# A change to a kernel

A Trainium2 kernel in raw Bass. Each change is traced through the code before it is run; then its result is given, and at the end why.

## The inputs

From the reference program:

~~~python
D_MODEL = 1024
BATCH = 1
SEQ = 512
DEPTH = 1
GRID_W = 64
CTX_LEN = 256
HEAD_DIM = 64
NA_WIDTH = D_MODEL // 2
NA_HEADS = NA_WIDTH // HEAD_DIM
NA_WIN_ROWS = 8
NA_WIN_COLS = 16
LRU_WIDTH = D_MODEL - NA_WIDTH
LRU_BLOCKS = 8
LRU_BLOCK = LRU_WIDTH // LRU_BLOCKS
CONV_W = 4
CONV_LEFT = (CONV_W - 1) // 2
LRU_C = 8.0
MIX_WIDTH = NA_WIDTH + LRU_WIDTH
IN_COLS = 3 * NA_WIDTH + 2 * LRU_WIDTH
SPLITS = (NA_WIDTH, 2 * NA_WIDTH, 3 * NA_WIDTH, 3 * NA_WIDTH + LRU_WIDTH)
N_EXPERTS = 16
N_GROUPS = 4
EXPERTS_PER_GROUP = N_EXPERTS // N_GROUPS
TOP_K = 2
EXPERT_FF = D_MODEL // 2
N_MOD = 6
ATTN_SCALE = HEAD_DIM ** -0.5
EPS = 1e-6
NEG_INF = -1e30
kernel_name = "hybrid_natten_rglru_groupmoe_dit"
~~~

The reference program's inputs, by name, type and shape:

~~~text
x: float32 [1, 512, 1024]
c: float32 [1, 1024]
ctx: float32 [1, 256, 1024]
c_ctx: float32 [1024]
w_mod: float32 [1, 1024, 6144]
b_mod: float32 [1, 6144]
norm_mix: float32 [1, 1024]
norm_ffn: float32 [1, 1024]
w_in: float32 [1, 1024, 2560]
w_out: float32 [1, 1024, 1024]
q_gain: float32 [1, 64]
k_gain: float32 [1, 64]
na_bias: float32 [1, 8, 15, 31]
conv_w: float32 [1, 4, 512]
conv_b: float32 [1, 512]
lru_w_r: float32 [1, 2, 8, 64, 64]
lru_b_r: float32 [1, 2, 512]
lru_w_i: float32 [1, 2, 8, 64, 64]
lru_b_i: float32 [1, 2, 512]
lru_lambda: float32 [1, 2, 512]
router_w: float32 [1024, 16]
router_b: float32 [16]
exp_w1: float32 [1, 16, 1024, 512]
exp_w3: float32 [1, 16, 1024, 512]
exp_w2: float32 [1, 16, 512, 1024]
~~~

## The kernel

This version passes the check below. Parts that the changes do not touch are left out, as marked.

~~~python
import concourse.bass as bass
from concourse import mybir
from contextlib import ExitStack
F32 = mybir.dt.float32
F32R = mybir.dt.float32r
I32 = mybir.dt.int32
U32 = mybir.dt.uint32
ALU = mybir.AluOpType
ACT = mybir.ActivationFunctionType
AX = mybir.AxisListType
P = 128
D = 1024
KD = D // P
T = 512
C = 256
NT = T // P
NC = C // P
GW = 64
GR = T // GW
# ... lines 20 to 22 left out
KW = 16
# ... lines 24 to 26 left out
NE = 16
NG = 4
EG = NE // NG
# ... lines 30 to 32 left out
KC = 2 * KW
# ... lines 34 to 39 left out
R = 32
CB = P // R
QD = D // CB
MAXT = 60
ORDER = [EG * (i % NG) + i // NG for i in range(NE)]
TRASH = T * CB
# ... lines 46 to 48 left out
C_BMOD, C_NMIX, C_NFFN, C_CW, C_CB, C_BR, C_BI, C_LAM, C_C, C_CC, C_QG, C_KG, NCOL = (
    0, 48, 56, 64, 80, 84, 92, 100, 108, 116, 124, 125, 126)
def build(nc, x, c, ctx_in, c_ctx, w_mod, b_mod, norm_mix, norm_ffn, w_in, w_out, q_gain, k_gain, na_bias,
# ... lines 52 to 59 left out
    with ctx:
        def sb(name, shape, dt=F32):
            return ctx.enter_context(nc.sbuf_tensor(name, shape, dt))
        def sem(name):
            return ctx.enter_context(nc.semaphore(name))
        def placed(name, words, shape):
            tensor = sb(name, shape)
            return tensor, nc.sbuf_base - 4 * words
        ring, ring_at = placed("ring", NSLOT * CH, [P, NSLOT, CH])
        pre, pre_at = placed("pre", 22560, [P, 22560])
        hx, hx_at = placed("hx", 6144, [P, 6144])
        mix, mix_at = placed("mix", 2 * MW * T, [P, 2 * MW, T])
        gax = sb("gax", [P, D])
        gfx = sb("gfx", [P, D])
        acct = sb("acct", [P, 512])
        ident = sb("ident", [P, P])
        ones = sb("ones", [P, P])
        col = sb("col", [P, NCOL])
        cs = sb("cs", [P, KD, 2])
        mod1 = sb("mod1", [P, 16, 2])
        a1 = sb("a1", [P, KD, 2])
        ab2 = sb("ab2", [P, 2, KD])
        lam = sb("lam", [P, 6, 8])
        half_b = sb("half_b", [P, 16])
        small = sb("small", [P, 64])
        rsum = sb("rsum", [P, 3, 32])
        mx = sb("mx", [P, 3, 4])
        rw = sb("rw", [P, KD, NE])
        rb = sb("rb", [P, NE])
        epsc = sb("epsc", [P, 1])
        pts = [acct[:, :], pre[:, 21504:21504 + 512]]
        xs = pre[:, 0:6144].rearrange("p (j d) -> p j d", j=NT + NC)
        bm = pre[:, 0:6144].rearrange("p (v h k) -> p v h k", v=3, h=H)
        qT = pre[:, 6144:8192].rearrange("p (m t) -> p m t", m=MW)
        kT = pre[:, 8192:11264].rearrange("p (m t) -> p m t", m=MW)
        V = pre[:, 11264:15872].rearrange("p (j d) -> p j d", j=9)
        bias_raw = pre[:, 11264:11264 + H * BROW].rearrange("p (h k) -> p h k", h=H)
        gate_w = pre[:, 13568:15616].rearrange("p (g n) -> p g n", g=16)
        uc = pre[:, 15872:15872 + MW * 772].rearrange("p (m t) -> p m t", m=MW)
        LT0 = 15872 + MW * 772
        l_t, l_i, l_q, l_a = (pre[:, LT0 + 772 * n:LT0 + 772 * n + UO] for n in range(4))
        l_h = pre[:, LT0 + 772 * 4:LT0 + 772 * 4 + T]
        rows = pre[0:NCOL, LT0:LT0 + P]
        hxT = hx[:, :].rearrange("p (k t) -> p k t", k=KD)
        x2 = hx[:, 0:4096].rearrange("p (j d) -> p j d", j=NT)
        prob = hx[:, 4096:6144].rearrange("p (b k) -> p b k", b=4)
# ... lines 106 to 109 left out
        mod_row = pre[:, 6144:8192]
        mod3_acc = pre[:, 15872:15872 + 1024].rearrange("p (s n) -> p s n", s=2)
        cs_cols = pre[:, 8192:9216].rearrange("p (k n) -> p k n", k=KD)
        hsum = sb("hsum", [P, 2, 2, H])
        ytmp = pre[:, 15872:15872 + 512]
        sq_out = pre[:, 20480:20480 + D]
        xn = pre[:, 8192:12288].rearrange("p (b d) -> p b d", b=NT)
        h2T = pre[:, 13312:15360].rearrange("p (b k t) -> p b k t", b=2, k=KD)
        rt = pre[:, 12288:14336]
        xg = [pre[:, 20480:20736], hx[:, 4608:4864]]
        xrow = hx[:, 4864:5120]
        xm = pre[:, 20736:20992]
        hsT = pre[:, 20992:21248]
        esil = pre[:, 21248:21376]
        eact = pre[:, 21376:21504]
        eT = pre[:, 21504:21632]
        ysb = [pre[:, 21632:21888], pre[:, 21888:22144]]
        gfx4 = pre[:, 22144:22400]
        tri = sb("tri", [P, P])
        tok_id = sb("tok_id", [P, NT], I32)
        tok_f = sb("tok_f", [P, NT])
# ... lines 131 to 142 stand in the diff
        cur_g = [nc.alloc_sbuf_tensor_at(f"cur_g{par}", [P, 1], I32, offset=hx_at + 4 * (4096 + 208 + 8 * par))
                 for par in range(2)]
        cur_s = [nc.alloc_sbuf_tensor_at(f"cur_s{par}", [P, 1], I32, offset=hx_at + 4 * (4096 + 192 + 8 * par))
                 for par in range(2)]
        lane4 = sb("lane4", [P, 1])
        pad_i = nc.alloc_sbuf_tensor_at("pad_i", [P, 64], I32, offset=hx_at + 4 * 4320)
        pad_row = hx[:, 4384:4384 + 64]
        plan = sb("plan", [1, 3 * NE], I32)
        gatew = sb("gatew", [P, 2, NT])
        B = [ctx.enter_context(nc.psum_tensor(f"bank{i}", [P, 512], F32)) for i in range(8)]
        names = """pool_step slots_turned vz tr_ev2 xn_out1 rows_in ident_s consts_ready cols_ps cols_ready cs_ready
            ssq_ready srt_ready xn_ready tr_ps tr_ev mod_ps mod_ev mod3_summed rows2_ps cs_wide
            hx_ready lam_ready u_ps u_ev conv_done g_ps g_ev macc red_ps red_ev gbc_ps gbc_ev
            gate_ps gate_a gate_i gate_t gate_q lru_free lru_done kq_ps kq_sq kq_ss kq_rt kq_ev kq_t
# ... lines 157 to 165 stand in the diff
         red_ps, red_ev, gbc_ps, gbc_ev, gate_ps, gate_a, gate_i, gate_t, gate_q, lru_free, lru_done,
# ... lines 167 to 175 stand in the diff
        psem = [sem(f"mod_piece{i}") for i in range(2)]
        wsem = [sem(f"chunk_in{i}") for i in range(NSLOT)]
        csem = [sem(f"expert_chunk{i}") for i in range(11)]
        def cols(w, n0, n=512):
            return w[:, n0:n0 + n].rearrange("(k p) n -> p k n", p=P)
        wm, wi, wo = w_mod[0], w_in[0], w_out[0]
        GB = (0, 1)
        YB = (2, 7)
        RB = (3, 5)
        VB = (3, 0, 4, 3, 4, 3)
# ... lines 186 to 206 left out
        PW = 256
# ... lines 208 to 210 left out
        homes = [pre[:, 4 * CH:5 * CH], ring[:, 3, :], ring[:, 1, :], pre[:, 0:CH], pre[:, CH:2 * CH], ring[:, 0, :],
                 ring[:, 2, :], mixf, pre[:, 2 * CH:3 * CH], hx[:, 0:CH], pre[:, 3 * CH:4 * CH]]
# ... lines 213 to 228 left out
        SB = ((0, 1), (3, 4))
# ... lines 230 to 232 left out
        def _(sp):
            for j in range(NT):
                sp.dma_start(xs[:, j, :], x_cols[QC * j:QC * (j + 1)]).then_inc(xsem[j], 16)
            for j in range(NC):
                sp.dma_start(xs[:, NT + j, :], ctx_in[0, P * j:P * (j + 1), :]).then_inc(xsem[NT + j], 16)
            for r0, n, src in param_rows[5:]:
                sp.dma_start(pre[r0:r0 + n, LT0:LT0 + P], src).then_inc(rows_in, 16)
            def pieces(n0, n1):
                for n in range(n0, n1):
                    if n < 2:
                        sp.wait_ge(mod3_summed, 1)
                    else:
                        sp.wait_ge(macc, n - 1)
                    sp.dma_start(piece(n), cols(wm, 2 * D + PW * n, PW)).then_inc(psem[n % 2], 16)
            for i, (name, src, s_, free) in enumerate(stream):
# ... lines 248 to 251 left out
                if free:
                    sp.wait_ge(*free)
                sp.dma_start(ring[:, s_, :].rearrange("p (k n) -> p k n", k=KD), src).then_inc(wsem[s_], 16)
            pieces(12, NP)
            def fetch(n):
                e, part = n // 3, n % 3
                if part < 2:
                    for w, src in enumerate((exp_w1, exp_w3)):
                        sp.dma_start(chunk13(e, part)[:, :, w, :], src[0, ORDER[e], 512 * part:512 * (part + 1), :].rearrange(
                            "(k p) n -> p k n", p=P)).then_inc(csem[n % NH], 16)
                else:
                    sp.dma_start(chunk2(e), exp_w2[0, ORDER[e]].rearrange("(k p) n -> p k n", p=P)).then_inc(csem[n % NH], 16)
            sp.wait_ge(lru_done, MW)
            fetch(0)
            sp.wait_ge(macc, NP)
            fetch(1)
            sp.wait_ge(v_ps, NT + NC)
            fetch(2)
            sp.wait_ge(sc_max, 2 * NPAIR)
            sp.wait_ge(sc_ps, 2 * NPAIR)
            fetch(3)
            fetch(4)
            sp.wait_ge(y_ps, 2 * NT)
            for n in range(5, 8):
                fetch(n)
            sp.wait_ge(xn_out, 8 * NT + 16)
            sp.wait_ge(xn_out1, 8 * NT + 16)
            sp.wait_ge(h2_ps, 2 * NT)
# ... lines 280 to 286 stand in the diff
                e, part = (n - NH) // 3, (n - NH) % 3
                if part == 0 or n == NH:
                    after = sp.value_load(plan[0:1, NE + ORDER[e + 1]:NE + ORDER[e + 1] + 1], min_val=2, max_val=MAXT)
                sp.wait_ge(yt_ps if part == 2 else h_ps, after)
                fetch(n)
            half = sp.value_load(plan[0:1, 3 * NE - 1:3 * NE], min_val=NE - 2, max_val=MAXT // 2 - 2)
            added = sp.snap(16 * half + 32)
            for par in range(2):
                sp.wait_ge(y_in[par], added)
            for j in range(NT):
                sp.dma_start(out_cols[QC * j:QC * (j + 1)],
                             acc_dram[T * j:T * (j + 1), :].rearrange("(c r q) n -> c r (q n)", r=GR, q=CB)).then_inc(
                                 fin_out, 16)
            sp.wait_ge(fin_out, 16 * NT)
        @block.gpsimd
        def _(pool):
            g = nc.gpsimd
            link_n = [0]
            def link(ins):
                link_n[0] += 1
                ins.then_inc(pch, 1)
                pool.wait_ge(pch, link_n[0])
            link(g.memset(ident[:], 0.0))
            g.affine_select(out=ident[:], in_=ident[:], compare_op=ALU.not_equal, fill=1.0, base=0,
                            pattern=[[-1, P]], channel_multiplier=1).then_inc(ident_s, 1)
            g.memset(ones[:], 1.0).then_inc(consts_ready, 1)
            g.memset(epsc[:], EPS).then_inc(consts_ready, 1)
# ... lines 314 to 323 stand in the diff
            pool.wait_ge(gw_z, 3)
            g.dma_start(gax[0:1, :], b_mod[0:1, 2 * D:3 * D]).then_inc(misc_in, 16)
            g.dma_start(gfx[0:1, :], b_mod[0:1, 5 * D:6 * D]).then_inc(misc_in, 16)
            for d in range(2):
                for gi, w in enumerate((lru_w_r, lru_w_i)):
                    for q in range(2):
                        g.dma_start(pre[HD * q:HD * (q + 1), 13568:15616].rearrange(
                            "p (d g m n) -> p d g m n", d=2, g=2, m=MW)[:, d, gi, :, HD * q:HD * (q + 1)],
                            w[0, d].rearrange("(m q) k n -> q k m n", q=2)[q]).then_inc(gw_in, 16)
            tz = table.rearrange("(a b) -> a b", a=1)
# ... lines 334 to 341 left out
            g.dma_start(rw[:], router_w.rearrange("(k p) e -> p k e", p=P)).then_inc(rw_in, 16)
            g.dma_start(rb[:],
                        bass.AP(tensor=router_b.tensor, offset=0, ap=[[0, P], [1, NE]])).then_inc(rw_in, 16)
            pool.wait_ge(tab_in, 48)
            for h in range(H):
                g.dma_start(bias_raw[:, h, :], bass.AP(tensor=table.tensor, offset=PAD - QC + TR * TC * h,
# ... lines 348 to 350 left out
            for v, q0 in enumerate((0, QC, GW - QC)):
                k0 = (KCOL0[0], KCOL0[1], KCOL0[3])[v]
                off = QC + k0 - q0
                def view(h, j0, j1):
                    a = bias_raw[:, h, BROW - 1 - off - j0:BROW - off - j0]
                    return bass.AP(tensor=a.tensor, offset=a.offset, ap=[list(a.ap[0]), [-TC, GR], [-1, j1 - j0]])
                for h in range(H):
                    dst = bm[:, v, h, :].rearrange("p (j r) -> p r j", r=GR)
                    if v == 0:
                        link(g.affine_select(out=dst, in_=view(h, 0, KC), compare_op=ALU.is_ge, fill=NEG,
                                             base=GR * (KW // 2) + GR - 1, pattern=[[0, GR], [GR, KC]],
                                             channel_multiplier=-1))
                        link(g.affine_select(out=dst[:, :, KW:KC], in_=dst[:, :, KW:KC], compare_op=ALU.is_ge,
                                             fill=NEG, base=GR * (KW // 2 - 1) - GR * KW,
                                             pattern=[[0, GR], [-GR, KC - KW]], channel_multiplier=1))
                    elif v == 1:
                        link(g.affine_select(out=dst, in_=view(h, 0, KC), compare_op=ALU.is_ge, fill=NEG,
                                             base=GR - 1, pattern=[[0, GR], [GR, KC]], channel_multiplier=-1))
                        link(g.affine_select(out=dst, in_=dst, compare_op=ALU.is_ge, fill=NEG,
                                             base=GR * (KW - 1), pattern=[[0, GR], [-GR, KC]],
                                             channel_multiplier=1))
                    else:
                        link(g.affine_select(out=dst, in_=view(h, 0, KC), compare_op=ALU.is_ge, fill=NEG,
                                             base=GR * (KW + KW // 2 - 1), pattern=[[0, GR], [-GR, KC]],
                                             channel_multiplier=1))
                        link(g.affine_select(out=dst[:, :, 0:KW], in_=dst[:, :, 0:KW], compare_op=ALU.is_ge,
                                             fill=NEG, base=-GR * (KW // 2) + GR - 1,
                                             pattern=[[0, GR], [GR, KW]], channel_multiplier=-1))
# ... lines 379 to 386 left out
            for j in range(NT):
                pool.wait_ge(xn2_ready, j + 1)
                g.dma_start(xn_dram[T * j:T * (j + 1), :].rearrange("(p q) n -> p (q n)", q=CB),
                            xn[:, j, :]).then_inc((xn_out, xn_out1)[j % 2], 16)
            for z in range(2):
                g.dma_start(xn_dram[TRASH + P * z:TRASH + P * (z + 1), :], xn[:, 0, 0:QD]).then_inc(
                    (xn_out, xn_out1)[z], 16)
            pool.wait_ge(x2_ready, 2 * NT)
            for j in range(NT):
                g.dma_start(acc_dram[T * j:T * (j + 1), :].rearrange("(p q) n -> p (q n)", q=CB),
# ... lines 397 to 402 stand in the diff
            g.tensor_tensor(pad_row, pad_row, lane4[:].to_broadcast([P, 64]), ALU.subtract).then_inc(pad_ready, 1)
            def gather(index, par):
                g.indirect_dma_start(out=xg[par], out_offset=None, in_=xn_dram, in_offset=bass.IndirectOffsetOnAxis(
                    ap=index.bitcast(U32), axis=0)).then_inc(xg_in[par], 16)
            def scatter(par):
                g.indirect_dma_start(out=acc_dram, out_offset=bass.IndirectOffsetOnAxis(
                    ap=cur_s[par][:].bitcast(U32), axis=0), in_=ysb[par], in_offset=None,
                    compute_op=ALU.add).then_inc(y_in[par], 16)
            pool.wait_ge(xn_out, 8 * NT + 16)
            pool.wait_ge(xn_out1, 8 * NT + 16)
            pool.wait_ge(acc_in, 16 * NT + 32)
            pool.wait_ge(slots_turned, 1)
            gather(slot_tok[:, 0:1], 0)
            gather(slot_tok[:, 1:2], 1)
            for n in (2, 3):
                pool.wait_ge(xr_ready, n - 1)
                gather(slot_tok[:, n:n + 1], n % 2)
            pool.wait_ge(plan_in, 1)
            half = pool.value_load(plan[0:1, 3 * NE - 1:3 * NE], min_val=NE - 2, max_val=MAXT // 2 - 2)
            def fetch_rows(h, par):
                indexed = pool.snap(2 * h + par - 3)
                pool.wait_ge(cur_g_ready, indexed)
                pool.sem_inc(pool_step, 1)
                gather(cur_g[par][:], par)
            def store_rows(h, par):
                indexed, scaled, stored = (pool.snap(n) for n in (2 * h + par + 1, 2 * h + par + 2, 16 * h))
                pool.wait_ge(cur_s_ready, indexed)
                pool.wait_ge(y_ev, scaled)
# ... lines 431 to 433 left out
            for u in range(2):
                pool.wait_ge(cur_g_ready, u + 1)
                gather(cur_g[u][:], u)
                pool.wait_ge(cur_s_ready, u + 1)
                pool.wait_ge(y_ev, u + 2)
# ... lines 439 to 447 left out
        def _(act):
            a = nc.scalar
            for r0, n, src in param_rows[:5]:
                act.dma_start(pre[r0:r0 + n, LT0:LT0 + P], src).then_inc(rows_in, 16)
            for r0, src in ((C_QG, q_gain), (C_KG, k_gain)):
                for q in range(2):
                    act.dma_start(pre[r0:r0 + 1, LT0 + HD * q:LT0 + HD * (q + 1)], src).then_inc(rows_in, 16)
# ... lines 455 to 457 left out
            for j in range(NT + NC):
# ... lines 459 to 461 left out
                a.activation(hx[:, 0:D], xs[:, j, :], ACT.Square, accum_out=small[:, j:j + 1]).then_inc(ssq_ready, 1)
# ... lines 463 to 546 left out
            def probs(p, z):
                i, b = 2 * p + z, 2 * (p % 2) + z
                bank = SB[p % 2][z]
# ... lines 550 to 592 left out
            a.activation(rt[:, 0:NT * NE], B[0][:, 0:NT * NE], ACT.Sigmoid).then_inc(aff_ready, 1)
            a.activation(esil[:, 0:1], epsc[:], ACT.Silu).then_inc(sil_warm, 1)
            def gate_half(n):
                act.wait_ge(h_ps, n + 1)
                a.activation(esil, H_[:, 0:P], ACT.Silu).then_inc(sil_ready, 1)
            def turned(n):
                act.wait_ge(t2_ps, n + 1)
                a.activation(eT, T_[:, 0:P], ACT.Copy).then_inc(t2_ev, 1)
            def next_rows(h, par):
                act.wait_ge(xg_in[par], 16 * h + 16)
                if not isinstance(h, int) or h + par:
                    act.wait_ge(t_ps, 2 * h + par)
                a.activation(xrow, xg[par], ACT.Copy).then_inc(xr_ready, 1)
            def gather_index(h, par):
                act.wait_ge(xg_in[par], 16 * h)
                act.wait_ge(xr_ready, 2 * h + par - 1)
                a.activation(cur_g[par][:], slot_tok[:, bass.ds(2 * h + par, 1)], ACT.Copy).then_inc(cur_g_ready, 1)
            def scatter_index(h, par):
                if not isinstance(h, int) or h:
                    act.wait_ge(y_in[par], 16 * h)
                a.activation(cur_s[par][:], slot_tok[:, bass.ds(2 * h + par, 1)], ACT.Copy).then_inc(cur_s_ready, 1)
            act.wait_ge(sil_warm, 1)
            act.wait_ge(slots_turned, 1)
            next_rows(0, 0)
            act.wait_ge(plan_in, 1)
            half = act.value_load(plan[0:1, 3 * NE - 1:3 * NE], min_val=NE - 2, max_val=MAXT // 2 - 2)
            next_rows(0, 1)
            def activation(gt):
                if not isinstance(gt, int) or gt:
                    act.wait_ge(act_ready, gt)
                gate_half(gt)
                if not isinstance(gt, int) or gt:
                    act.wait_ge(yt_ps, gt)
# ... lines 626 to 656 left out
        def _(dve):
            v = nc.vector
            link_n = [0]
            def link(ins):
                link_n[0] += 1
                ins.then_inc(dch, 1)
                dve.wait_ge(dch, link_n[0])
            for q in range(CB):
                v.memset(lane4[R * q:R * (q + 1), :], float(q - CB)).then_inc(lane_set, 1)
# ... lines 666 to 675 left out
            v.tensor_copy(cs_cols.rearrange("p k (s n) -> p (k s) n", s=2),
                          cs[:].rearrange("p k s -> p (k s)").unsqueeze(2).to_broadcast([P, 2 * KD, HD])).then_inc(
# ... lines 678 to 726 left out
            def mod_piece(n):
# ... lines 728 to 730 left out
                if n == 0:
                    dve.wait_ge(misc_in, 32)
                    dve.wait_ge(cs_ready, 1)
                if quarter in (0, 3):
                    dst = (gax if quarter == 0 else gfx)[:, PW * (n % 4):PW * (n % 4 + 1)]
                else:
                    dst = acct[:, PW * (n % 2):PW * (n % 2 + 1)]
# ... lines 738 to 763 left out
            def reduced(n):
                dve.wait_ge(red_ps, n + 1)
                dst = ab2[:, 1 - n // 2, 4 * (n % 2):4 * (n % 2 + 1)]
                jc = C_BMOD + 3 * KD + 4 * n
                v.tensor_tensor(dst, B[7][:, 0:4], col[:, jc:jc + 4], ALU.add).then_inc(red_ev, 1)
            def kq_evac(i):
                dve.wait_ge(kq_t, i + 1)
                j, dst, gain = (i, kT, col[:, C_KG:C_KG + 1]) if i < NT + NC else (i - NT - NC, qT, small[:, 30:31])
# ... lines 772 to 777 left out
            def kq_norm(i):
# ... lines 779 to 783 left out
                v.tensor_tensor(knat[:, b, :].rearrange("p (h d) -> p h d", h=H),
                                B[3 + b][:, :].rearrange("p (h d) -> p h d", h=H),
                                hsum[:, b, 1, :].unsqueeze(2).to_broadcast([P, H, HD]), ALU.mult).then_inc(kq_ev, 1)
# ... lines 787 to 837 left out
            def broadcast_row(i):
                dst = (gax, gfx)[i // 2]
                dve.wait_ge(gbc_ps, i + 1)
                v.tensor_copy(dst[:, 512 * (i % 2):512 * (i % 2 + 1)], B[GB[i]][:, :]).then_inc(gbc_ev, 1)
# ... lines 842 to 846 left out
            def score(p, z):
                t, m = p // MW, p % MW
                b = 2 * (p % 2) + z
                bank = SB[p % 2][z]
# ... lines 851 to 856 left out
                link(v.tensor_tensor(prob[:, b, 0:256], B[bank][:, 0:256], bm[:, var, 2 * m + z, :], ALU.add))
                link(v.tensor_reduce(mx[:, 0, b:b + 1], prob[:, b, 0:256], AX.X, ALU.max))
                link(v.tensor_reduce(mx[:, 1, b:b + 1], B[bank][:, 256:512], AX.X, ALU.max))
                v.tensor_scalar(mx[:, 2, b:b + 1], mx[:, 0, b:b + 1], mx[:, 1, b:b + 1], -1.0, ALU.max,
                                ALU.mult).then_inc(sc_max, 1)
            def prob_norm(p):
# ... lines 863 to 865 left out
                link(v.reciprocal(rsum[:, 2, sl], rsum[:, 2, sl]))
# ... lines 867 to 899 left out
            link(v.reciprocal(small[:, 24:27], small[:, 24:27]))
# ... lines 901 to 906 left out
            link(v.reciprocal(small[:, 27:28], small[:, 27:28]))
            normalise(3)
            NTE = NT * NE
            aff = rt[:, 0:NTE].rearrange("p (j e) -> p j e", j=NT)
            def rv(n, w=NE):
                return rt[:, 64 * n:64 * n + NT * w].rearrange("p (j e) -> p j e", j=NT)
            def bc(a2, w):
                return a2.to_broadcast([P, NT, w])
            sel, oh1, oh2, tmp, tmp2, rev16, rev4 = (rv(n) for n in range(1, 8))
            gs, gm, gmask = rv(9, NG), rv(10, NG), rv(11, NG)
            hi, lo, hi2 = rv(12, 8), rv(13, 8), rv(14, 8)
            m1 = rt[:, 960:960 + NT].unsqueeze(2)
            m2 = rt[:, 968:968 + NT].unsqueeze(2)
            upto, ntile, basev, halves_n = (counts[:, n, :] for n in range(4))
            wk = [rt[:, 1100 + 8 * n:1100 + 8 * n + 2 * NT].rearrange("p (k j) -> p k j", k=2) for n in range(4)]
            for e in range(NE):
                ins = v.memset(rev16[:, :, e:e + 1], float(NE - e))
            link(ins)
# ... lines 925 to 930 stand in the diff
                link(v.tensor_tensor(dst, src, bc(m1, w), ALU.is_equal))
                link(v.tensor_tensor(dst, dst, rev, ALU.mult))
                link(v.tensor_reduce(m2, dst, AX.X, ALU.max))
                link(v.tensor_tensor(dst, rev, bc(m2, w), ALU.is_equal))
            dve.wait_ge(aff_ready, 1)
            dve.wait_ge(rw_in, 32)
            link(v.tensor_tensor(sel, aff, rb[:].unsqueeze(1).to_broadcast([P, NT, NE]), ALU.add))
            s4 = sel.rearrange("p j (g e) -> p (j g) e", e=EG)
            hv, lv, h2v = (z.rearrange("p j (g e) -> p (j g) e", e=2) for z in (hi, lo, hi2))
            link(v.tensor_tensor(hv, s4[:, :, 0:2], s4[:, :, 2:4], ALU.max))
# ... lines 941 to 947 left out
            link(v.tensor_tensor(gmf, g1, g2, ALU.max))
            link(v.tensor_tensor(gsf, gsf, gmf, ALU.add))
            first_max(gs, rev4[:, :, 0:NG], gmask, NG)
            gmb = gmask.rearrange("p j g -> p (j g)").unsqueeze(2).to_broadcast([P, NT * NG, EG])
            t4 = tmp.rearrange("p j (g e) -> p (j g) e", e=EG)
            t24 = tmp2.rearrange("p j (g e) -> p (j g) e", e=EG)
            link(v.tensor_tensor(t4, s4, gmb, ALU.mult))
            link(v.tensor_scalar(gmask, gmask, 1.0, -NEG, ALU.subtract, ALU.mult))
            link(v.tensor_tensor(t24, t4, gmb, ALU.add))
# ... lines 957 to 1013 stand in the diff
            link(v.tensor_scalar(half, half, -ROUND / R, -2.0, ALU.add, ALU.add))
            link(v.scalar_tensor_tensor(out=end, in0=half, scalar=2.0, in1=end, op0=ALU.mult, op1=ALU.subtract))
# ... lines 1016 to 1029 stand in the diff
                return ab2[:, n, :].rearrange("p (c k) -> p k c", k=2).unsqueeze(3).to_broadcast([P, 2, CB, R])
            def quads(ap):
                return ap.rearrange("p (k c t) -> p k c t", k=2, c=CB)
            def rows_ready(n):
                dve.wait_ge(t_ps, n + 1)
                v.tensor_tensor(quads(xm), quads(X_[:, 0:QD]), wide(0), ALU.mult).then_inc(xm_ready, 1)
                dve.wait_ge(xm_ready, n + 1)
                v.tensor_tensor(quads(hsT), quads(xm), wide(1), ALU.add).then_inc(hs_ready, 1)
            def gated(n):
                dve.wait_ge(sil_ready, n + 1)
                v.tensor_tensor(eact, esil, H_[:, P:2 * P], ALU.mult).then_inc(act_ready, 1)
            def scaled(h, par):
                if not isinstance(h, int) or h:
                    dve.wait_ge(y_in[par], 16 * h)
                dve.wait_ge(yt_ps, 2 * h + par + 1)
                v.scalar_tensor_tensor(out=ysb[par], in0=Y_[:, 0:QD], scalar=gate_tab[:, bass.ds(2 * h + par, 1)],
                                       in1=gfx4, op0=ALU.mult, op1=ALU.mult).then_inc(y_ev, 1)
            dve.sem_inc(t2_ev, 1)
            dve.sem_inc(y_ev, 1)
            rows_ready(0)
            dve.wait_ge(plan_in, 1)
            dve.wait_ge(gf_ev, 1)
            half = dve.value_load(plan[0:1, 3 * NE - 1:3 * NE], min_val=NE - 2, max_val=MAXT // 2 - 2)
            def tile_step(gt):
                dve.wait_ge(t2_ps, gt)
# ... lines 1055 to 1071 left out
        def _(pe):
            te = nc.tensor
            pe.wait_ge(rows_in, 16 * 14)
            pe.wait_ge(ident_s, 1)
            te.transpose(B[7][:, 0:NCOL], rows, ident[0:NCOL, 0:NCOL]).then_inc(cols_ps, 1)
            def modulation(n):
# ... lines 1078 to 1081 left out
                for k in range(KD):
                    ins = te.matmul(B[6 + n % 2][:, :], cs_cols[:, k, :], slot[:, k, :], start=(k == 0),
# ... lines 1084 to 1089 left out
            for k in range(KD):
# ... lines 1091 to 1093 left out
                for j in range(NT):
                    ins = te.transpose(B[(2 * k) % 6][:, P * j:P * (j + 1)], xs[:, j, P * k:P * (k + 1)], ident[:])
                ins.then_inc(tr_ps, 1)
                for j in range(NC):
                    ins = te.transpose(B[(2 * k + 1) % 6][:, P * j:P * (j + 1)], xs[:, NT + j, P * k:P * (k + 1)],
# ... lines 1099 to 1104 left out
            for n in range(12, 2 * KD):
                for c2 in range(2):
                    te.matmul(B[7][:, 2 * n + c2:2 * n + c2 + 1], mod3_acc[:, c2, P * (n - 12):P * (n - 11)],
                              ones[:, 0:1], start=True, stop=True)
            pe.wait_ge(mod_ev, 3)
            for n in range(12):
                ins = te.matmul(B[7][:, 2 * n:2 * n + 2], mod_row[:, P * n:P * (n + 1)], ident[:, 0:P:HD],
                                start=True, stop=True)
            ins.then_inc(rows2_ps, 1)
            def project(slot, m, bank, done, lo=0, n=T):
                for k in range(KD):
                    if m == 0 and done is u_ps:
                        pe.wait_ge(hx_ready, 2 * k + (1 if lo == 0 else 2))
                    ins = te.matmul(B[bank][:, 0:n], slot[:, k, P * m:P * (m + 1)], hxT[:, k, lo:lo + n],
                                    start=(k == 0), stop=(k == KD - 1))
                ins.then_inc(done, 1)
            def reduce_mod(n):
# ... lines 1122 to 1124 left out
                for q in range(4):
                    ins = te.matmul(B[7][:, q:q + 1], acct[:, P * q:P * (q + 1)], ones[:, 0:1], start=True, stop=True)
# ... lines 1127 to 1144 left out
            def gates(n):
# ... lines 1146 to 1153 left out
                te.matmul(B[0][:, :], wr, uc[:, m, XO:XO + T], start=True, stop=True)
                te.matmul(B[1][:, :], wi_, uc[:, m, XO:XO + T], start=True, stop=True)
                te.matmul(B[2][:, 0:C], wr, uc[:, m, 0:C], start=True, stop=True)
                te.matmul(B[2][:, C:2 * C], wi_, uc[:, m, 0:C], start=True, stop=True).then_inc(gate_ps, 1)
# ... lines 1158 to 1209 left out
            def scores(p):
# ... lines 1211 to 1215 left out
                for c0, k0, k1 in ((0, GR * KCOL0[t], GR * (KCOL0[t] + KC)), (256, T, T + C)):
                    for z in range(2):
                        o = HD * z
                        ins = te.matmul(B[SB[p % 2][z]][:, c0:c0 + 256], qT[o:o + HD, m, P * t:P * (t + 1)],
# ... lines 1220 to 1222 left out
            def turn_probs(p, z):
# ... lines 1224 to 1227 left out
                for q in range(4):
                    ins = te.transpose(B[5][:, P * q:P * (q + 1)], prob[:, b, P * q:P * (q + 1)], ident[:])
                ins.then_inc(pt_ps, 1)
            def values(p):
# ... lines 1232 to 1238 left out
                for q in range(4):
                    for z in range(2):
                        ins = te.matmul(B[6][HD * z:HD * (z + 1), P * m:P * (m + 1)],
# ... lines 1242 to 1245 left out
            def project_out(n):
# ... lines 1247 to 1256 left out
                ins = te.matmul(B[YB[hf]][:, :], mix[:, k, P * j:P * (j + 1)], out_at[hf][0][:, k, :], start=(k == MW),
# ... lines 1258 to 1271 left out
            def router(j):
# ... lines 1273 to 1278 left out
                for k in range(KD):
                    ins = te.transpose(B[RB[j % 2] + k // 4][:, P * (k % 4):P * (k % 4 + 1)],
# ... lines 1281 to 1283 left out
            def logits(j):
                if j == 0:
                    pe.wait_ge(rw_in, 32)
                for k in range(KD):
                    pe.wait_ge(h2_ev, KD * j + k + 1)
                    ins = te.matmul(B[0][:, NE * j:NE * (j + 1)], h2T[:, j % 2, k, :], rw[:, k, :],
# ... lines 1290 to 1294 left out
                project_out(n)
            logits(0)
            router(2)
            logits(1)
            router(3)
            logits(2)
            logits(3)
            pe.wait_ge(macc, NP)
            pe.wait_ge(x2_ready, 2 * NT)
            for q in range(CB):
# ... lines 1305 to 1321 stand in the diff
                    if first and k % 4 == 0:
                        pe.wait_ge(csem[(3 * e + k // 4) % NH], landed_at[3 * e + k // 4])
                    w = chunk13(e, k // 4)
                    at = P * (k % 2) + R * (k // 2)
                    for q in range(CB):
                        ins = te.matmul(H_[R * q:R * (q + 1), 0:2 * P].rearrange("p (w n) -> p w n", w=2),
                                        hsT[:, at:at + R], w[:, k % 4, :, P * q:P * (q + 1)], start=(k == 0),
                                        stop=(k == KD - 1))
                ins.then_inc(h_ps, 1)
            def turn_rows(n):
                pe.wait_ge(xr_ready, n + 1)
                for z in range(2):
                    ins = te.transpose(X_[:, P * z:P * (z + 1)], xrow[:, P * z:P * (z + 1)], ident[:])
                ins.then_inc(t_ps, 1)
            def turn_act(n):
                pe.wait_ge(act_ready, n + 1)
                te.transpose(T_[:, 0:P], eact, ident[:]).then_inc(t2_ps, 1)
            def rows_out(n1, e):
                pe.wait_ge(t2_ev, n1 + 1)
                pe.wait_ge(y_ev, n1)
                pe.wait_ge(csem[(3 * e + 2) % NH], landed_at[3 * e + 2])
                w = chunk2(e)
                for c in range(4):
                    for q in range(CB):
                        ins = te.matmul(Y_[R * q:R * (q + 1), 0:QD], eT[:, R * c:R * (c + 1)],
                                        w[:, c, QD * q:QD * (q + 1)], start=(c == 0), stop=(c == 3))
                ins.then_inc(yt_ps, 1)
            turn_rows(0)
            pe.wait_ge(plan_in, 1)
            pe.wait_ge(t2_ev, 1)
            pe.wait_ge(gf_ev, 1)
            for e in range(NE):
                tiles = pe.value_load(plan[0:1, e:e + 1], min_val=1, max_val=MAXT)
                base = pe.value_load(plan[0:1, NE + ORDER[e]:NE + ORDER[e] + 1], min_val=0, max_val=MAXT) if e else 0
                products(base, e, True)
                turn_rows(base + 1)
                if e:
                    rows_out(base, e - 1)
                turn_act(base)
                with pe.Fori(1, tiles) as t:
                    gt = base + t
# ... lines 1363 to 1366 left out
            total = pe.value_load(plan[0:1, 3 * NE - 1:3 * NE], min_val=NE - 2, max_val=MAXT // 2 - 2) * 2 + 4
# ... lines 1368 to 1386 left out
~~~

## The check

Each version is built for the chip and then run in the instruction-level simulator with its race detector on. The run must end, and the outputs must be finite and agree with the reference within bounds. A version can fail by a data race, a semaphore race, a deadlock, NaN or inf, wrong values, a read of memory that it has not written, or a refusal by the build. The simulator fills memory that was never written with NaN and refuses most reads of bytes that still belong to an earlier tile.

## Change 1, to the kernel above

~~~diff
--- before.py
+++ after.py
@@ -131,12 +131,14 @@
         tile_n, row_n = sb("tile_n", [P, 2, NT]), sb("row_n", [P, 2, NT])
         cnt_id = sb("cnt_id", [P, P], I32)[:]
         sel_m = rt[:, 256:256 + NT * NE]
-        before = rt[:, 1200:1200 + (NT + 1) * NE]
-        oh_row = h2T[:, 1, 0:2, :].rearrange("p k t -> p (k t)").rearrange("p (n r) -> p n r", r=R)
-        oh_tile = pre[:, 14592:14592 + 8 * MAXT].rearrange("p (b n) -> p b n", b=8)
-        oh_val = pre[:, 15424:15424 + 16 * MAXT].rearrange("p (b n) -> p b n", b=8)
+        before = pre[:, 16320:16320 + NT * NE]
+        row_tok = pre[:, 13568:13568 + 2 * NT * P].rearrange("p (n r) -> p n r", r=P)
+        oh_tile = pre[:, 15616:15616 + 8 * MAXT].rearrange("p (b n) -> p b n", b=8)
+        row_gate = pre[:, 14592:14592 + 2 * NT * P].rearrange("p (n r) -> p n r", r=P)
         counts = sb("counts", [P, 4, NE])
-        cnt_row = sb("cnt_row", [P, P])
+        cnt_row = sb("cnt_row", [P, 64])
+        lane_i = nc.alloc_sbuf_tensor_at("lane_i", [P, P], I32, offset=hx_at + 4 * 5120)
+        lane_row = hx[:, 5248:5248 + P]
         slot_tok = nc.alloc_sbuf_tensor_at("slot_tok", [P, 64], I32, offset=hx_at + 4 * 4096)
         gate_tab = hx[:, 4160:4160 + MAXT]
         idx_f = hx[:, 4224:4224 + MAXT]
@@ -157,9 +159,9 @@
             kq_done v_ps v_ev vodd_in tab_z tab_in raw_in bm_ready sc_ps sc_max prob_ready prob_done
             pt_ps pt_ev o_ps ot_ev xr_in y_ps x2_ready sq2 rt2 xn2_ready h2_ps h2_ev lg_ps aff_ready
             dch ach pch gw_z gw_in rank_m oh_ready oh_used rank_ps plan_in xn_out tok_ready t_ps
-            sil_ready act_ready t2_ps t2_ev fin_out misc_in rw_in h_ps xm_ready
-            hs_ready yt_ps y_ev cur_g_ready cur_s_ready acc_in gf_ps gf_ev lane_set sil_warm
-            pad_ready xr_ready""".split()
+            sil_ready act_ready t2_ps t2_ev fin_out misc_in rw_in h_ps xm_ready hs_ready yt_ps y_ev
+            cur_g_ready cur_s_ready acc_in gf_ps gf_ev lane_set sil_warm pad_ready xr_ready
+            pick_ready total_ps row_ready lanes_ready""".split()
         (pool_step, slots_turned, vz, tr_ev2, xn_out1, rows_in, ident_s, consts_ready, cols_ps,
          cols_ready, cs_ready, ssq_ready, srt_ready, xn_ready, tr_ps, tr_ev, mod_ps, mod_ev,
          mod3_summed, rows2_ps, cs_wide, hx_ready, lam_ready, u_ps, u_ev, conv_done, g_ps, g_ev, macc,
@@ -167,9 +169,10 @@
          kq_ps, kq_sq, kq_ss, kq_rt, kq_ev, kq_t, kq_done, v_ps, v_ev, vodd_in, tab_z, tab_in, raw_in,
          bm_ready, sc_ps, sc_max, prob_ready, prob_done, pt_ps, pt_ev, o_ps, ot_ev, xr_in, y_ps,
          x2_ready, sq2, rt2, xn2_ready, h2_ps, h2_ev, lg_ps, aff_ready, dch, ach, pch, gw_z, gw_in,
-         rank_m, oh_ready, oh_used, rank_ps, plan_in, xn_out, tok_ready, t_ps,
-         sil_ready, act_ready, t2_ps, t2_ev, fin_out, misc_in, rw_in, h_ps, xm_ready, hs_ready, yt_ps,
-         y_ev, cur_g_ready, cur_s_ready, acc_in, gf_ps, gf_ev, lane_set, sil_warm, pad_ready, xr_ready) = [sem(n) for n in names]
+         rank_m, oh_ready, oh_used, rank_ps, plan_in, xn_out, tok_ready, t_ps, sil_ready, act_ready,
+         t2_ps, t2_ev, fin_out, misc_in, rw_in, h_ps, xm_ready, hs_ready, yt_ps, y_ev, cur_g_ready,
+         cur_s_ready, acc_in, gf_ps, gf_ev, lane_set, sil_warm, pad_ready, xr_ready, pick_ready,
+         total_ps, row_ready, lanes_ready) = [sem(n) for n in names]
         xg_in = [sem(f"rows_in{par}") for par in range(2)]
         y_in = [sem(f"sums_in{par}") for par in range(2)]
         xsem = [sem(f"x_in{j}") for j in range(NT + NC)]
@@ -280,7 +283,7 @@
             fetch(8)
             sp.wait_ge(acc_in, 16 * NT + 32)
             fetch(9)
-            sp.wait_ge(slots_turned, 1)
+            sp.wait_ge(oh_used, 2)
             fetch(10)
             sp.wait_ge(plan_in, 1)
             for n in range(NH, 3 * NE):
@@ -314,10 +317,10 @@
             link(g.memset(tri[:], 1.0))
             g.affine_select(out=tri[:], in_=tri[:], compare_op=ALU.is_gt, fill=0.0, base=0,
                             pattern=[[1, P]], channel_multiplier=-1).then_inc(consts_ready, 1)
-            link(g.iota(tok_id[:], [[P, NT]], base=1, channel_multiplier=1))
+            link(g.iota(tok_id[:], [[CB * P, NT]], base=CB, channel_multiplier=CB))
             link(g.tensor_copy(tok_f[:], tok_id[:]))
             link(g.iota(cnt_id, [[1, P]], base=0, channel_multiplier=0))
-            g.tensor_copy(cnt_row[:], cnt_id).then_inc(tok_ready, 1)
+            g.tensor_copy(cnt_row[:], cnt_id[:, 0:64]).then_inc(tok_ready, 1)
             g.memset(gax[:], 0.0).then_inc(gw_z, 1)
             g.memset(gfx[:], 0.0).then_inc(gw_z, 1)
             g.memset(pre[:, 13568:15616], 0.0).then_inc(gw_z, 1)
@@ -397,6 +400,8 @@
                             x2[:, j, :]).then_inc(acc_in, 16)
             for z in range(2):
                 g.dma_start(acc_dram[TRASH + P * z:TRASH + P * (z + 1), :], x2[:, 0, 0:QD]).then_inc(acc_in, 16)
+            link(g.iota(lane_i[:], [[0, CB], [1, R]], base=0, channel_multiplier=0))
+            g.tensor_copy(lane_row, lane_i[:]).then_inc(lanes_ready, 1)
             link(g.iota(pad_i[:], [[0, 32], [P, 2]], base=TRASH, channel_multiplier=1))
             link(g.tensor_copy(pad_row, pad_i[:]))
             pool.wait_ge(lane_set, CB)
@@ -925,6 +930,7 @@
             for e in range(NG):
                 ins = v.memset(rev4[:, :, e:e + 1], float(NG - e))
             link(ins)
+            v.memset(before[:, 0:NE], 0.0)
             link(v.memset(halves_n, 0.0))
             def first_max(src, rev, dst, w):
                 link(v.tensor_reduce(m1, src, AX.X, ALU.max))
@@ -957,57 +963,62 @@
             first_max(tmp2, rev16, oh1, NE)
             link(v.scalar_tensor_tensor(out=tmp2, in0=oh1, scalar=2.0 * NEG, in1=tmp2, op0=ALU.mult, op1=ALU.add))
             first_max(tmp2, rev16, oh2, NE)
-            link(v.tensor_tensor(tmp, oh1, oh2, ALU.add))
+            v.tensor_tensor(tmp, oh1, oh2, ALU.add).then_inc(pick_ready, 1)
+            dve.wait_ge(pick_ready, 1)
             bf = before.rearrange("p (j e) -> p j e", e=NE)
-            link(v.memset(bf[:, 0, :], 0.0))
-            for j in range(NT):
+            for j in range(NT - 1):
                 ins = v.tensor_tensor(bf[:, j + 1, :], bf[:, j, :], tmp[:, j, :], ALU.add)
-                if j < NT - 1:
+                if j < NT - 2:
                     link(ins)
             ins.then_inc(rank_m, 1)
             oh_both = rt[:, 2 * NTE:4 * NTE].rearrange("p (k j e) -> p k j e", k=2, j=NT)
             picked = rt[:, 5 * NTE:7 * NTE].rearrange("p (k j e) -> p k j e", k=2, j=NT)
             def both(a, w):
                 return a.unsqueeze(1).to_broadcast([P, 2, NT, w])
-            link(v.tensor_tensor(picked, oh_both, both(aff, NE), ALU.mult))
-            link(v.tensor_reduce(wk[0], picked, AX.X, ALU.add))
-            link(v.tensor_tensor(wk[2][:, 0, :], wk[0][:, 0, :], wk[0][:, 1, :], ALU.add))
-            link(v.reciprocal(wk[2][:, 0, :], wk[2][:, 0, :]))
-            link(v.tensor_tensor(gatew[:], wk[0], wk[2][:, 0:1, :].to_broadcast([P, 2, NT]), ALU.mult))
-            dve.wait_ge(rank_ps, 1)
+            dve.wait_ge(total_ps, 1)
             link(v.tensor_scalar(ntile.rearrange("p (m g) -> p m g", g=NG),
-                                 B[1][:, NTE:NTE + NE].rearrange("p (g m) -> p m g", g=NG), float(R + 1), R / 2 - 0.5,
+                                 B[2][:, 0:NE].rearrange("p (g m) -> p m g", g=NG), float(R + 1), R / 2 - 0.5,
                                  ALU.max, ALU.add))
             link(v.tensor_scalar(ntile, ntile, ROUND, None, ALU.add))
             link(v.tensor_scalar(ntile, ntile, -ROUND, 1.0 / R, ALU.add, ALU.mult))
             link(v.tensor_tensor_scan(upto, ones[:, 0:NE], ntile, 0.0, ALU.mult, ALU.add))
             link(v.tensor_tensor(basev.rearrange("p (g m) -> p m g", g=NG), upto.rearrange("p (m g) -> p m g", g=NG),
                                  ntile.rearrange("p (m g) -> p m g", g=NG), ALU.subtract))
+            link(v.tensor_tensor(picked, oh_both, both(basev.unsqueeze(1).to_broadcast([P, NT, NE]), NE), ALU.mult))
+            link(v.tensor_reduce(wk[1], picked, AX.X, ALU.add))
+            dve.wait_ge(rank_ps, 1)
             link(v.tensor_tensor(picked, oh_both, both(B[1][:, 0:NTE].rearrange("p (j e) -> p j e", j=NT), NE),
                                  ALU.mult))
             link(v.tensor_reduce(wk[0], picked, AX.X, ALU.add))
-            link(v.tensor_tensor(picked, oh_both, both(basev.unsqueeze(1).to_broadcast([P, NT, NE]), NE), ALU.mult))
-            link(v.tensor_reduce(wk[1], picked, AX.X, ALU.add))
             link(v.tensor_scalar(wk[2], wk[0], 0.5 - R / 2, ROUND, ALU.add, ALU.add))
             link(v.tensor_scalar(wk[2], wk[2], -ROUND, None, ALU.add))
+            v.tensor_tensor(row_n[:], wk[0], wk[2], ALU.subtract)
             link(v.scalar_tensor_tensor(out=tile_n[:], in0=wk[2], scalar=1.0 / R, in1=wk[1], op0=ALU.mult,
                                         op1=ALU.add))
-            link(v.tensor_tensor(row_n[:], wk[0], wk[2], ALU.subtract))
             dve.wait_ge(tok_ready, 1)
-            tile_f, row_f = (a[:].rearrange("p k j -> p (k j)") for a in (tile_n, row_n))
-            def match(dst, numbers, n0, n1, w):
-                return v.tensor_tensor(dst[:, n0:n1, :], cnt_row[:, 0:w].unsqueeze(1).to_broadcast([P, n1 - n0, w]),
-                                       numbers[:, n0:n1].unsqueeze(2).to_broadcast([P, n1 - n0, w]), ALU.is_equal)
-            link(match(oh_tile, tile_f, 0, 2 * NT, MAXT))
-            v.tensor_tensor(oh_val[:, :, 0:MAXT].rearrange("p (k j) n -> p k j n", k=2),
-                            oh_tile.rearrange("p (k j) n -> p k j n", k=2),
-                            both(tok_f[:].unsqueeze(2).to_broadcast([P, NT, MAXT]), MAXT),
-                            ALU.mult).then_inc(oh_ready, 1)
-            v.tensor_tensor(oh_val[:, :, MAXT:2 * MAXT], oh_tile,
-                            gatew[:].rearrange("p k j -> p (k j)").unsqueeze(2).to_broadcast([P, 2 * NT, MAXT]),
-                            ALU.mult).then_inc(oh_ready, 1)
-            match(oh_row, row_f, 0, 2 * NT, R).then_inc(oh_ready, 1)
+            dve.wait_ge(lanes_ready, 1)
+            v.tensor_tensor(oh_tile, cnt_row[:, 0:MAXT].unsqueeze(1).to_broadcast([P, 2 * NT, MAXT]),
+                            tile_n[:].rearrange("p k j -> p (k j)").unsqueeze(2).to_broadcast([P, 2 * NT, MAXT]),
+                            ALU.is_equal).then_inc(oh_ready, 1)
+            for n in range(2 * NT):
+                v.tensor_scalar(row_tok[:, n, :], lane_row, row_n[:, n // NT, n % NT:n % NT + 1],
+                                tok_f[:, n % NT:n % NT + 1], ALU.is_equal, ALU.mult).then_inc(row_ready, 1)
+            link(v.tensor_tensor(picked, oh_both, both(aff, NE), ALU.mult))
+            link(v.tensor_reduce(wk[0], picked, AX.X, ALU.add))
+            link(v.tensor_tensor(wk[2][:, 0, :], wk[0][:, 0, :], wk[0][:, 1, :], ALU.add))
+            link(v.reciprocal(wk[2][:, 0, :], wk[2][:, 0, :]))
+            link(v.tensor_tensor(gatew[:], wk[0], wk[2][:, 0:1, :].to_broadcast([P, 2, NT]), ALU.mult))
+            for n in range(2 * NT):
+                v.tensor_scalar(row_gate[:, n, :], lane_row, row_n[:, n // NT, n % NT:n % NT + 1],
+                                gatew[:, n // NT, n % NT:n % NT + 1], ALU.is_equal, ALU.mult).then_inc(row_ready, 1)
             link(v.memset(slot_tok[:, MAXT:64], 0))
+            dve.wait_ge(oh_used, 1)
+            found = B[6][:, 0:MAXT]
+            dve.wait_ge(pad_ready, 1)
+            link(v.scalar_tensor_tensor(out=idx_f, in0=found, scalar=0.0, in1=pad_row[:, 0:MAXT], op0=ALU.is_equal,
+                                        op1=ALU.mult))
+            v.scalar_tensor_tensor(out=slot_tok[:, 0:MAXT], in0=found, scalar=lane4[:], in1=idx_f, op0=ALU.add,
+                                   op1=ALU.add).then_inc(slots_turned, 1)
             end, half = (a[:, NE - 1:NE] for a in (upto, halves_n))
             link(v.tensor_scalar(half, end, 0.5, 0.25, ALU.mult, ALU.add))
             link(v.tensor_scalar(half, half, ROUND / R, None, ALU.add))
@@ -1016,14 +1027,8 @@
             link(v.scalar_tensor_tensor(out=ntile[:, NE - 1:NE], in0=end, scalar=4.0, in1=ntile[:, NE - 1:NE],
                                         op0=ALU.add, op1=ALU.add))
             v.tensor_copy(plan[0:1, :], counts[0:1, 1:4, :].rearrange("p a e -> p (a e)")).then_inc(plan_in, 1)
-            dve.wait_ge(oh_used, 1)
-            found = B[6][:, 0:MAXT]
-            dve.wait_ge(pad_ready, 1)
-            link(v.scalar_tensor_tensor(out=idx_f, in0=found, scalar=0.0, in1=pad_row[:, 0:MAXT], op0=ALU.is_equal,
-                                        op1=ALU.mult))
-            link(v.scalar_tensor_tensor(out=idx_f, in0=found, scalar=float(CB), in1=idx_f, op0=ALU.mult, op1=ALU.add))
-            v.tensor_scalar(slot_tok[:, 0:MAXT], idx_f, lane4[:], None, ALU.add).then_inc(slots_turned, 1)
-            link(v.tensor_copy(gate_tab, B[6][:, MAXT:2 * MAXT]))
+            dve.wait_ge(oh_used, 2)
+            link(v.tensor_copy(gate_tab, B[3][:, 0:MAXT]))
             dve.wait_ge(gf_ps, 1)
             v.tensor_copy(gfx4, B[7][:, 0:QD]).then_inc(gf_ev, 1)
             def wide(n):
@@ -1305,17 +1310,20 @@
                 ins = te.matmul(B[7][R * q:R * (q + 1), 0:QD], ones[:, 0:R], gfx[:, QD * q:QD * (q + 1)], start=True,
                                 stop=True)
             ins.then_inc(gf_ps, 1)
+            pe.wait_ge(pick_ready, 1)
+            for j in range(NT):
+                ins = te.matmul(B[2][:, 0:NE], ones[:], sel_m[:, NE * j:NE * (j + 1)], start=(j == 0), stop=(j == NT - 1))
+            ins.then_inc(total_ps, 1)
             pe.wait_ge(rank_m, 1)
             te.matmul(B[1][:, 0:NT * NE], tri[:], sel_m, start=True, stop=False)
-            te.matmul(B[1][:, 0:NT * NE], ones[:], before[:, 0:NT * NE], start=False, stop=True)
-            te.matmul(B[1][:, NT * NE:(NT + 1) * NE], ones[:], before[:, NT * NE:(NT + 1) * NE], start=True,
-                      stop=True).then_inc(rank_ps, 1)
-            pe.wait_ge(oh_ready, 3)
-            for n in range(2 * NT):
-                for q in range(CB):
-                    ins = te.matmul(B[6][R * q:R * (q + 1), 0:2 * MAXT], oh_row[:, n, :], oh_val[:, n, :],
-                                    start=(n == 0), stop=(n == 2 * NT - 1))
-            ins.then_inc(oh_used, 1)
+            te.matmul(B[1][:, 0:NT * NE], ones[:], before, start=False, stop=True).then_inc(rank_ps, 1)
+            pe.wait_ge(oh_ready, 1)
+            for bank, matched in ((6, row_tok), (3, row_gate)):
+                for n in range(2 * NT):
+                    pe.wait_ge(row_ready, 2 * NT * (bank == 3) + n + 1)
+                    ins = te.matmul(B[bank][:, 0:MAXT], matched[:, n, :], oh_tile[:, n, :], start=(n == 0),
+                                    stop=(n == 2 * NT - 1))
+                ins.then_inc(oh_used, 1)
             def products(n, e, first):
                 pe.wait_ge(hs_ready, n + 1)
                 for k in range(KD):
~~~

### Trace

1. The hunks, in order.
 - Buffers: `before` moves to `pre[16320:16384]` (64 words); `row_tok` is `pre[13568:14592]`, `row_gate` is `pre[14592:15616]`, `oh_tile` is `pre[15616:16096]`. `cnt_row` shrinks to 64. `lane_i` and `lane_row` take hx words 5120–5376.
 - Semaphores: four new names, in the list and the tuple.
 - SP: `fetch(10)` waits `oh_used` 2 in place of `slots_turned` 1.
 - Pool: `tok_id` is scaled by CB; the `cnt_row` copy is cut; an iota and a copy make `lane_row`.
 - DVE: `before` row 0 is zeroed early; `pick_ready`; counts come from B[2]; the one-hots become `row_tok` and `row_gate`; the slot table comes before `plan`; gates come from B[3].
 - PE: count matmuls into B[2], ranks in B[1], slot matmuls into B[6] and B[3].

2. Names. The tuple ends `pick_ready, total_ps, row_ready, lanes_ready`, matching the list's end. `xr_ready` keeps its place before them. SBUF growth is negative: `cnt_row` loses 64 words and the new tensors alias existing storage.

3. Overlap inside `pre`. `rt` is `pre[12288:14336]`, so `row_tok` starts at rt word 1280. The printed rt uses end at `wk[3]`, 1100+24+8 = 1132. `picked` is words 320–448 and `sel_m` 256–320. No printed live rt word is hit. `row_tok` and `row_gate` cover h2T words still needed by `logits(3)`. DVE writes them after `dve.wait_ge(total_ps, 1)`, and that increment comes from a PE matmul issued after `logits(3)`. The Trainium skill's TensorE page states that matmuls complete in program order, so those reads are over.

4. The early `v.memset(before[:, 0:NE], 0.0)` lies in `ytmp` (15872–16384). Is `ytmp` still read? The memset follows `normalise(3)`, which needs the finished x2. The lines that consume `ytmp` are left out; the x2 chain is the visible order. The home starting at `4 * CH`, if CH is 8·512 = 4096 as the ring view `(k n)` with 512-column chunks indicates, starts at 16384, exactly past `before`. The memset is followed by `link(v.memset(halves_n, 0.0))`; VectorE is strict FIFO, and its linked wait covers the earlier memset as the `rev16` group's last link does.

5. Prefix sums. NT = 4: j=0 and j=1 are linked, j=2 increments `rank_m`. Row 0 is zero, rows 1–3 are written, so all 64 words exist when PE reads `before`. `tmp` is rv(4), words 256–320, which is `sel_m`; `pick_ready` 1 orders it for DVE and PE. No later printed DVE op writes it. The removed fifth row held totals; B[2] now sums `sel_m` over j=0..3, start at 0 and stop at 3, the same number in every partition.

6. B[2] was YB[0]. PE passes `pe.wait_ge(x2_ready, 2 * NT)` before the count matmuls, after the output halves were consumed. DVE reads B[2] after `total_ps`, while PE may write B[1]: different banks. B[1] is read after `rank_ps`. B[1] is opened by `tri` with start and closed by `ones` with `before`; no other group opens in that bank now.

7. `row_n` is written without a link. Its next neighbour is the linked `tile_n` write; the wait after it comes after `row_n` in the same FIFO queue, so `row_n` is complete when the one-hot loop starts. `wk[0]` is overwritten later only after that wait. The gate chain then links `picked`, `wk[0]`, `wk[2]` and `gatew` in turn, so `row_gate` reads a settled `gatew`.

8. New operands. `lane_row` is written by Pool's copy from `lane_i`; the iota is linked first, `[[0, 4], [1, 32]]` gives 128 values, 0–31 four times. DVE waits `lanes_ready` 1. hx 5120–5376 avoids `xg[1]` (4608–4864), `xrow` (4864–5120) and the index tables; it lay inside `prob`, but Pool has passed `x2_ready` 8, after attention's output. `tok_f` and `cnt_row` are covered by `tok_ready` 1. The two pointer scalars of each `tensor_scalar` are both fp32, so they have the same dtype, as the VectorE page requires.

9. Slot matmuls. For bank 6, n=0 waits `row_ready` 1, n=4 waits 5, n=7 waits 8. For bank 3 the waits are 9, 13, 16. DVE makes eight increments in each loop, total 16. `oh_ready` needs 1 and gets 1 from `oh_tile`. `oh_used` reaches 1 after bank 6 and 2 after bank 3, both from PE in order. Each lhsT is [128,128], each rhs [128,60], output [128,60]: one bank.

10. Values. `tok_f` = 4·(128j + p + 1). Row q·32+r of `found` is that number for the token whose row is r, or 0. `lane4` = q − 4, so a filled slot is 4·token + q, as before. For an empty slot, `idx_f` is `pad_row` = pad_i − lane4, and adding `lane4` gives pad_i. For token 511, q=3: 2048 − 1 = 2047, the last real row. The scale by 4 adds no significant bits. Each vector op has at most one PSUM tensor (`found` with SBUF `pad_row` or `idx_f`), legal under the PSUM page's one-input limit.

11. `fetch(10)` writes `pre[12288:16384]`, covering rt, both row tables, `oh_tile` and `before`. Does it start too early? `oh_used` 2 follows the last bank 3 matmul, which waits `row_ready` 16, the last `row_gate` write. All printed rt reads on DVE, the gate chain included, precede that write. After it DVE touches only hx words above 4096, `counts`, `plan`, PSUM and `gfx4`. The old wait on `slots_turned` protected nothing else there.

12. B[3] was RB[0]. `logits(2)` waits the `h2_ev` counts of token block 2, so the evacuation of its last transposes is done. DVE reads B[6] after `oh_used` 1 while PE fills B[3]: no shared bank. `gate_tab` reads B[3] after `oh_used` 2. Could PE overwrite it first? `products` comes after `pe.wait_ge(gf_ev, 1)`, which follows the linked gate copy. Only `turn_rows(0)` comes earlier, writing X_. The bank of X_ is in left-out lines; if it were B[3], the copy and the transpose would be unordered. Nothing printed shows it.

13. Deadlock. `plan_in` now comes after `slots_turned`, which needs `oh_used` 1 and `pad_ready`. Pool's `lanes_ready` and `pad_ready` follow `xn2_ready`, `x2_ready` and `lane_set`, all of them earlier DVE work or output projection. PE reaches `oh_used` 2 before any wait on `plan_in`. ACT's first row waits `slots_turned` and the first gather, both free of `plan_in`; Pool's third gather needs `xr_ready` 1 from that row, its fourth `xr_ready` 2 after `plan_in`. No cycle appears.

14. Weighing. No certain fault is found. The riskiest new access is the earlier `fetch(10)` over live routing tables, closed by `sp.wait_ge(oh_used, 2)` with the PE wait on `row_ready` 16. What remains open is the bank of X_ against B[3], and the left-out use of `ytmp`; either would appear as a data race. The forecast is a pass.

Verdict before the run: it passes the check (chance of passing: 85 in 100).

### Result

The version passed the check. It also gave the right result on a Trainium2 chip.

## Why change 1 passed

A near version failed with a data race:

~~~text
RaceCondition: Single-core race (core 0)
WRITE(pre) without proper synchronization with prior op READ(pre) which is PE instruction #841, but this WRITE is only synchronized with PE instructions through #807.
Prior Instruction I-4065 :  PE Matmult wait:S[h2_ev]>=18 out=[dt.float32@bank0_set+32:[[512, 128], [1, 16]]] in=[dt.float32@rw_set+16:[[128, 128], [1, 16]], dt.float32@pre_set+13440:[[22560, 128], [1, 128]]] start_tensor_calc=False stop_tensor_calc=False tile_size=(128, 128) tile_position=(0, 0) 
Current Instruction I-2713 : DVE Memset wait:S[dch]>=351 out=[dt.float32@pre_set+13488:[[22560, 128], [1, 16]]] mode=Const constant=0 
~~~

From that version to this one:

~~~diff
--- before.py
+++ after.py
@@ -132,5 +132,5 @@
         cnt_id = sb("cnt_id", [P, P], I32)[:]
         sel_m = rt[:, 256:256 + NT * NE]
-        before = rt[:, 1200:1200 + NT * NE]
+        before = pre[:, 16320:16320 + NT * NE]
         row_tok = pre[:, 13568:13568 + 2 * NT * P].rearrange("p (n r) -> p n r", r=P)
         oh_tile = pre[:, 15616:15616 + 8 * MAXT].rearrange("p (b n) -> p b n", b=8)
@@ -284,5 +284,5 @@
             sp.wait_ge(acc_in, 16 * NT + 32)
             fetch(9)
-            sp.wait_ge(slots_turned, 1)
+            sp.wait_ge(oh_used, 2)
             fetch(10)
             sp.wait_ge(plan_in, 1)
~~~

The easiest place to break was the zeroing of `before`. The kernel before the change cleared row 0 after `dve.wait_ge(aff_ready, 1)`, which comes from ACT's sigmoid over the finished logits. The change hoists `v.memset(before[:, 0:NE], 0.0)` ahead of that wait, while router matmuls may still read `h2T`, `pre[13312:15360]`.

In the near version `before` began at `rt` word 1200, so at pre 12288 + 1200 = 13488. The message shows I-2713 writing 16 words there, while I-4065 reads 128 words from 13440, up to 13568. Its `h2_ev` 18 = 8·2 + 1 + 1 and bank0+32 identify `logits(2)`, k=1. DVE was synchronised only through PE #807, and the read is #841. That the hoist needs storage outside `h2T` comes from code and message together.

`before = pre[:, 16320:16320 + NT * NE]` lies outside `h2T`, in the last 64 words of `ytmp`. The other printed routing writes into `h2T` words, `wk` (pre 13388 to 13420), `row_tok` and `row_gate`, come after `aff_ready` and `total_ps`.

The second differing line, `sp.wait_ge(oh_used, 2)`, holds `fetch(10)` until the bank 3 matmuls have read `row_gate`. `slots_turned` needs only `oh_used` 1, so the near version likely had a second race there; the message does not show it (not run).

The trace in hindsight. The forecast was right. Step 11 decided the chunk fetch soundly. Step 4 rightly accepted `before` in `ytmp` but did not say what the address protects: the hoisted memset precedes `aff_ready`, and `h2T` is still being read.

Step 11 is false in "DVE touches only hx words above 4096, `counts`, `plan`, PSUM and `gfx4`": DVE also writes `xm`, `hsT`, `eact` and `ysb`, at pre 20736 and above, outside the fetched chunk.

Steps 4 and 12 rested on left-out lines, the uses of `ytmp` and the bank of `X_`; the passing run showed no race at either. Step 4's CH of 4096 was inferred. Step 13 is inexact in one name: in the printed code `lanes_ready` is raised before Pool's wait on `lane_set`, so only `pad_ready` follows that wait; the absence of a cycle is not affected.

To carry over. When a memset is hoisted above a semaphore wait, list what still reads those bytes under another view of the same buffer, since the old wait may have been their only protection. When a table's reads are split into two groups, make the refill wait for the second group's count.
